# A change to a kernel

A Trainium2 kernel in raw Bass. Each change is traced through the code before it is run; then its result is given, and at the end why.

## The inputs

From the reference program:

~~~python
D_MODEL = 1024
BATCH = 1
SEQ = 256
DEPTH = 2
N_A = DEPTH // 2
N_B = DEPTH - N_A
N_DENSE = (DEPTH + 1) // 2
N_MOE = DEPTH // 2
N_MEM = 256
M_HEADS = 4
M_HEAD_DIM = 64
M_W = M_HEADS * M_HEAD_DIM
A_HEADS = 4
A_QK_DIM = 96
A_V_DIM = 192
A_CHUNK = 64
A_QK_W = A_HEADS * A_QK_DIM
A_V_W = A_HEADS * A_V_DIM
A_IN = 2 * A_QK_W + 2 * A_V_W + 2 * A_HEADS + M_W
MIX_A = A_V_W + M_W
B_HEADS = 6
Q_LORA = 384
KV_LORA = 256
QK_NOPE = 128
QK_ROPE = 64
V_HEAD = 128
B_QK_HEAD = QK_NOPE + QK_ROPE
B_IN = Q_LORA + M_W
MIX_B = B_HEADS * V_HEAD + M_W
ROPE_THETA = 10000.0
Q_BLOCK = 128
D_FF = 3584
N_EXPERTS = 8
TOP_K = 2
EPS = 1e-6
kernel_name = "yoco_mlstm_mla_memory_moe_block"
~~~

The reference program's inputs, by name, type and shape:

~~~text
x: float32 [1, 256, 1024]
mem: float32 [1, 256, 1024]
positions: int32 [1, 256]
a_norm: float32 [1, 1024]
a_w_in: float32 [1, 1024, 2568]
a_gate_bias: float32 [1, 8]
a_head_norm: float32 [1, 768]
a_w_out: float32 [1, 1024, 1024]
b_norm: float32 [1, 1024]
b_w_in: float32 [1, 1024, 640]
b_q_a_norm: float32 [1, 384]
b_w_uq: float32 [1, 384, 1152]
b_q_head_norm: float32 [1, 192]
b_w_out: float32 [1, 1024, 1024]
kv_norm: float32 [1024]
w_dkv: float32 [1024, 320]
kv_a_norm: float32 [256]
w_ukv: float32 [256, 1536]
k_head_norm: float32 [192]
mem_norm: float32 [2, 1024]
mem_w_kv: float32 [2, 1024, 512]
mem_q_norm: float32 [2, 64]
mem_k_norm: float32 [2, 64]
ffn_norm: float32 [2, 1024]
dense_w_gate_up: float32 [1, 1024, 7168]
dense_w_down: float32 [1, 3584, 1024]
moe_router: float32 [1, 1024, 8]
moe_w_gate_up: float32 [1, 8, 1024, 7168]
moe_w_down: float32 [1, 8, 3584, 1024]
~~~

## The kernel

This version passes the check below. Parts that the changes do not touch are left out, as marked.

~~~python
from contextlib import ExitStack
import numpy as np
import concourse.bass as bass
from concourse import mybir
ALU = mybir.AluOpType
ACT = mybir.ActivationFunctionType
AX = mybir.AxisListType
F32 = mybir.dt.float32
FR = mybir.dt.float32r
I32 = mybir.dt.int32
U32 = mybir.dt.uint32
P = 128
# ... lines 13 to 19 left out
def build(nc, T, out):
    SEQ, D = T["x"].shape[1:]
    NT = SEQ // P
# ... lines 23 to 37 left out
    FF = T["dense_w_down"].shape[1]
# ... lines 39 to 52 left out
    HD = D // 2
# ... lines 54 to 60 left out
    FB = 2 * P
    NB = FF // FB
    PER = 3 * NB
    W = 2 * FB
    FFN = [("gu", 0, 0), ("gu", 0, 1)]
    for b in range(1, NB):
        FFN += [("gu", b, 0), ("gu", b, 1), ("dn", b - 1, 0)]
    FFN.append(("dn", NB - 1, 0))
    assert NB % 2 == 0 and PER % SLOTS == 0 and PER % CUTS == 0 and len(FFN) == PER
# ... lines 70 to 77 left out
    def expert_parts(gu, dn, b, q):
        if q < 4:
            return [(cols(gu, g * FF + b * EB, g * FF + (b + 1) * EB)[:, 2 * q:2 * q + 2, :], slice(0, 2),
                     slice(g * EB, (g + 1) * EB)) for g in range(2)]
        f = 4 * b + 2 * (q - 4)
        return [(rows(dn)[:, f + kk:f + kk + 1, :], slice(kk, kk + 1), slice(0, D)) for kk in range(2)]
    def gu_item(b):
        return max(3 * b - 1, 0)
    def dn_item(b):
        return min(3 * b + 4, PER - 1)
    def ffn_parts(gu, dn, n):
        kind, b, h = FFN[n]
        if kind == "gu":
            return [(cols(gu, g * FF + b * FB, g * FF + (b + 1) * FB)[:, h * KH:(h + 1) * KH, :],
                     KH, slice(0, KH), slice(g * FB, (g + 1) * FB)) for g in range(2)]
        return [(rows(dn)[:, 2 * b + kk:2 * b + kk + 1, :], 2, slice(kk, kk + 1), slice(0, D)) for kk in range(2)]
    FFN0 = len(stream)
# ... lines 95 to 115 left out
    with ExitStack() as ctx:
# ... lines 117 to 119 left out
        def S(name):
            if name not in sems:
                sems[name] = ctx.enter_context(nc.semaphore(name))
            return sems[name]
        PS = ctx.enter_context(nc.psum_tensor("PS", [P, 8, 512], F32))
# ... lines 125 to 148 left out
        before = sb("before", [P, P])
# ... lines 150 to 182 left out
        def carve(at, *shape):
            n = int(np.prod(shape))
            v = arena[:, at:at + n]
            if len(shape) == 1:
                return v
            names = "abcd"[:len(shape)]
            return v.rearrange(f"p ({' '.join(names)}) -> p {' '.join(names)}",
                               **{c: s for c, s in zip(names, shape)})
        xflat = xn[:, :, :].rearrange("p a b -> p (a b)")
        tflat = xT[:, :, :].rearrange("p a b -> p (a b)")
        memS = tflat.rearrange("p (t d) -> p t d", t=NT)
        mqS = tflat[:, 0:512].rearrange("p (t n) -> p t n", t=NT)
        mqT = tflat[:, 512:1024].rearrange("p (a s) -> p a s", a=2)
        A0 = 4096
        grow = arena[0:NG, A0:A0 + P]
        qN = carve(A0, NT, aqw)
        kN = carve(A0 + NT * aqw, NT, aqw)
        og = carve(A0, NT, avw)
        qT = carve(5632, AH, SEQ)
        kT = carve(6656, AH, SEQ)
        VW = AV + 1
        v1 = carve(7680, NT, AH, VW)
        kS = carve(9224, NT, MW)
        gS = carve(9736, NT, 2 * AH)
        gat = xflat[0:AH, 0:8 * SEQ].rearrange("p (a b) -> p a b", a=8)
        gi, gf, gt, glf, gG, ga, gM, gone = (gat[:, r] for r in range(8))
        gm, gem = gf, gt
        gneg_hi, gneg_lo = gatr[0:AH, 3], gatr[0:AH, 7]
        gN = sb("gN", [P, 2, NT, AH])
        den = sb("den", [P, NT * AH])
        Dm = mix[:, :, :].rearrange("p a b -> p (a b)")[:, 0:AH * 384].rearrange("p (a b) -> p a b", a=AH)
        PmT = xflat[:, 0:AH * 384].rearrange("p (a b) -> p a b", a=AH)
        mP = xn[:, :, :].rearrange("p a (h m) -> p a h m", h=MH)
# ... lines 216 to 221 stand in the diff
        qF = carve(0, NT * BH, QKH)
        kTn = carve(2304, BH, SEQ)
        kTr = arena[0:ROPE, 3840:3840 + BH * SEQ].rearrange("p (h s) -> p h s", h=BH)
        kF = carve(5376, NT * BH, NOPE)
        kR = carve(6912, NT * BH, ROPE)
        zS = carve(7680, NT, KVL + ROPE)
        cqS = carve(8320, NT, QL)
        qR = xflat[:, 2 * D - NT * BH * ROPE:2 * D].rearrange("p (c n) -> p c n", n=ROPE)
        mqS1 = carve(9088, NT, MW)
        mqT1 = carve(9600, 2, SEQ)
        qTn = xT[:, 0:BH, :]
        qTr = xflat[0:ROPE, 0:BH * SEQ].rearrange("p (h s) -> p h s", h=BH)
        tmp = xflat[:, 0:NT * BH * ROPE].rearrange("p (c n) -> p c n", n=ROPE)
        krot = rot[:, 0:2].rearrange("p a t n -> p (a t n)").rearrange("p (t n) -> p t n", t=NT)
        sqF, ksq, qsq = xflat, arena[:, 2304:2304 + NT * BH * NOPE], carve(7680, NT, BH, QKH)
        vF = mix[:, :, 0:BH * VH].rearrange("p t (h b) -> p t h b", b=VH)
        Pb = carve(5376, BH, 384)
        PT = carve(0, BH, 384)
        o = 2 * NT * FB
        Sx = carve(o, NT, CAP); o += NT * CAP
        tok_f = carve(o, NT); o += NT
        gate, gate_next = carve(o, 1)[0:CAP], carve(o + 1, 1)[0:CAP]; o += 2
        xe_ = slice(0, CAP)
        NC = PASSES * NE
        iota = carve(o, CAP); o += CAP
        iotai = arena[:, o:o + CAP].bitcast(I32); o += CAP
        m8 = carve(o, NT, 8); o += NT * 8
        idxf = carve(o, NT, 8); o += NT * 8
        idx8 = arena[:, o:o + NT * 8].bitcast(U32).rearrange("p (a b) -> p a b", a=NT); o += NT * 8
        oh1 = carve(o, NT, NE); o += NT * NE
        oh2 = carve(o, NT, NE); o += NT * NE
        picked = carve(o, NT + 1, NE); o += (NT + 1) * NE
        first_slot = carve(o, CAP); o += CAP
# ... lines 255 to 306 left out
            t = tile[:, 0:groups(name)]
            if len(v.shape) == 4:
                t = t.rearrange("p (a b) -> p a b", a=v.shape[1])
            return t
        def sq_of(name):
            v = nview[name][0]
            n = int(np.prod(v.shape[1:]))
            if name in ("mq0", "mk0"):
                base = tflat[:, 1024:1024 + n]
            elif name == "mq1":
                base = xflat[:, 0:n]
            else:
                at = {"hm": 5632, "mk1": 5632 + NT * avw}[name]
                base = arena[:, at:at + n]
            if len(v.shape) == 4:
                return base.rearrange("p (a b c) -> p a b c", a=v.shape[1], b=v.shape[2])
            return base.rearrange("p (a b) -> p a b", a=v.shape[1])
        def bcast(ap, n):
            return bass.AP(ap.tensor, ap.offset, [list(d) for d in ap.ap] + [[0, n]])
        gcol = {}
        at = 0
        for name, n in (("a_norm", KD), ("b_norm", KD), ("kv_norm", KD), ("mem0", KD), ("mem1", KD), ("ffn0", KD),
                        ("ffn1", KD), ("head", avw // P), ("q_a", QL // P), ("kv_a", KVL // P),
                        ("memq0", 1), ("memq1", 1), ("memk0", 1), ("memk1", 1), ("kh", 1), ("qh", 1)):
            gcol[name] = at
            at += n
        assert at == NG
        block = ctx.enter_context(nc.Block())
        PLACED = [(half, t) for half in range(2) for t in range(NT)]
        KQT = [("k", rope, g) for rope in (False, True) for g in range(BH // 2)] + [("q", rope, g) for g in range(BH // 2) for rope in (False, True)]
        KQB = (4, 5, 6, 7, 4, 5, 2, 3, 6, 7, 4, 5)
        PTB = [6, 7, 3, 6, 7]
        X1B = (2, 3, 4, 5)
        def gu_bank(b):
# ... lines 341 to 346 stand in the diff
        def count(r, per_block, const):
            return const if r is None else r * (2 * per_block) + const
        def upto(i, per_expert, const):
            return i * per_expert + const
        def cut_item(b):
            return {0: [3], 1: [5]}.get(b, [n for n in (3 * b + 1, 3 * b + 2) if n < PER])
        def next_item(b):
            return 4 if b == 0 else 3 * b + 3
        W0 = stream[0][1].shape[2]
        FIRST = [slice(part * 2 * W0, (part + 1) * 2 * W0) for part in range(2)]
        def front_cut(n):
            w = int(np.prod(stream[n][1].shape[1:]))
            h, j = place[n], n % CUTS
            src, hi, lo = ring[:, h * SLOT:h * SLOT + w], whi[:, j, 0:w], wlo[:, j, 0:w]
            name = stream[n][0]
            of = {"memkv0": "mem0", "memkv1": "mem1", "dkv": "kv_norm", "cq": "b_norm", "mq": "b_norm"}
            part, half = name.split(".") if "." in name else (name, 0)
            if part not in of:
                return [(src, hi, lo, None)]
            nk = stream[n][1].shape[1]
            k0, g = w // nk, gcol[of[part]] + int(half) * KH
            return [(src[:, k * k0:(k + 1) * k0], hi[:, k * k0:(k + 1) * k0], lo[:, k * k0:(k + 1) * k0], gains[:, g + k:g + k + 1])
                    for k in range(nk)]
        def over(ap, n):
            dims = [list(d) for d in ap.ap]
            return bass.AP(ap.tensor, ap.offset, dims[:1] + [[0, n]] + dims[1:])
        MIXB = {"a": (2, 3, 0, 3), "b": (3, 0, 1, 1)}
        MIXN = {"a": (0, 1, 2, 3), "b": (1, 2, 3, 0)}
        def expert_bank(i, b):
            return 6 if is_first(i) and b == 1 else 0
        def expert_slot(i, b, q):
            m = expert_item(i, b, q)
            return m, (E0 + m) % SLOTS, (ECUT + m) % CUTS
# ... lines 380 to 383 left out
        def through(name):
            return item[name] + 1
        @block.sync
        def _(sp):
# ... lines 388 to 414 left out
            for n, (name, view) in enumerate(stream):
# ... lines 416 to 418 left out
                if view is None:
                    fill_ffn(place[n], T["dense_w_gate_up"][0], T["dense_w_down"][0], n - FFN0)
# ... lines 421 to 467 left out
            for n, (half, t) in enumerate(PLACED):
                sp.wait_ge(S("x_sum"), 10 + n)
                cols_ = slice(half * HD, (half + 1) * HD)
                sp.dma_start(out[0][t * P:(t + 1) * P, cols_], xres[:, t, cols_]).then_inc(S("rows_out"), 16)
# ... lines 472 to 581 left out
        def _(act):
# ... lines 583 to 596 left out
                        act.wait_ge(S(f"mem_in{g}"), 16)
                    if name == "x0":
                        act.wait_ge(S(f"x_in{g}"), 16)
                    if name in SUMMED:
                        act.wait_ge(S("x_sum"), SUMMED[name][g])
                    last = nc.scalar.activation(junk[:, g * w:(g + 1) * w], v[:, g], ACT.Square, scale=float(w) ** -0.5, accum_out=sums(name)[:, g:g + 1])
                last.then_inc(S("sums"), 1)
            def y_out():
                nc.scalar.activation(ys, PS[0:CAP, 4:6, :].rearrange("p a n -> p (a n)"), ACT.Copy, scale=gate[:, 0:1]).then_inc(S("y_out"), 1)
            def x_high(i):
                if is_first(i):
                    for half, (there, done) in enumerate((("half_gathered", "half_xhi"), ("gathered", "xhi_ready"))):
                        act.wait_ge(S(there), 1)
                        nc.scalar.activation(xhi[:, half * KH:(half + 1) * KH, xe_], PS[:, 6 + half, 0:KH * CAP].rearrange("p (k n) -> p k n", n=CAP),
                                             ACT.Copy).then_inc(S(done), 1)
                    return
                act.wait_ge(S("gathered"), i + 1)
                nc.scalar.activation(xhi[:, :, xe_], PS[:, 6:8, 0:4 * CAP].rearrange("p a (k n) -> p a k n", n=CAP),
                                     ACT.Copy).then_inc(S("xhi_ready"), 1)
            def hi_of(n, r=None):
                act.wait_ge(S("through"), count(r, 3, FFN0 + n - CUTS + 1))
                h = place[FFN0 + n]
                act.wait_ge(S(f"slot_full{h}"), count(r, 16, filled_at[FFN0 + n]))
                nc.scalar.activation(whi[:, (FFN0 + n) % CUTS, :], ring[:, h * SLOT:(h + 1) * SLOT], ACT.Copy).then_inc(S("highs"), 1)
            def block(b, r=None):
                for n in cut_item(b):
                    hi_of(n, r)
                act.wait_ge(S("through"), count(r, 3, FFN0 + gu_item(b) + 2))
                for t in range(NT):
                    last = nc.scalar.activation(sil[:, t], PS[:, gu_bank(b) + t, 0:FB], ACT.Silu, scale=rx[:, t:t + 1])
                last.then_inc(S("silu"), 1)
                if next_item(b) < PER:
                    hi_of(next_item(b), r)
# ... lines 630 to 636 stand in the diff
                with act.Fori(0, len(REST)) as r:
                    for b in (2, 3):
                        block(b, r)
                for b in (NB - 2, NB - 1):
                    block(b)
            def expert_hi(i, b, q):
                m, h, j = expert_slot(i, b, q)
                act.wait_ge(S("through"), upto(i, PERE, NS + m - CUTS + 1))
                act.wait_ge(S(f"slot_full{h}"), upto(i, EXPERT_FILLS, BASE_FILLS[h] + 32 * (m // SLOTS + 1)))
                nc.scalar.activation(whi[:, j, :], ring[:, h * SLOT:(h + 1) * SLOT], ACT.Copy).then_inc(S("highs"), 1)
            def hidden_high(n):
                act.wait_ge(S("h_turned"), n)
                nc.scalar.activation(hhiE, PS[:, 3, 0:4 * CAP].rearrange("p (c s) -> p c s", c=4), ACT.Copy).then_inc(S("h_high"), 1)
            def expert(i, last=False):
                first = is_first(i)
                for b in range(NBE):
                    if b == 0 and not first:
                        expert_hi(i, 0, 0)
                        expert_hi(i, 0, 1)
                    if b > 0 or not first:
                        expert_hi(i, b, 2)
                        hidden_high(i * NBE + (NB + b))
                    if b == 1 and not first:
                        y_out()
                    expert_hi(i, b, 3)
                    if b > 0 or not first:
                        expert_hi(i, b, 4)
                        expert_hi(i, b, 5)
                    else:
                        expert_hi(i, 1, 0)
                    act.wait_ge(S("through"), upto(i, PERE, NS + expert_item(i, b, 3) + 1))
                    nc.scalar.activation(silE, PS[0:CAP, expert_bank(i, b), :], ACT.Silu).then_inc(S("silu"), 1)
                    if b < NBE - 1:
# ... lines 670 to 684 left out
            def mem_turned(l, tb):
                for b in range(2):
                    act.wait_ge(S("mem_pt"), 4 * l + 2 * b + 1)
                    nc.scalar.activation(mPT[:, b, 0:2].rearrange("p h m q -> p (h m q)"), PS[:, tb + 2 * b, :],
                                         ACT.Copy).then_inc(S("mem_pt_even"), 1)
            def front_hi(n):
                if n >= CUTS:
                    act.wait_ge(S("through"), n - CUTS + 1)
                act.wait_ge(S(f"slot_full{place[n]}"), filled_at[n])
                for src, hi, _, gain in front_cut(n):
                    last = nc.scalar.activation(hi, src, ACT.Copy, scale=1.0 if gain is None else gain)
                last.then_inc(S("highs"), 1)
            def split_high(turned, done, gain_name, turn, bank, pair):
                act.wait_ge(S(turned), turn + 1)
                for k in (2 * pair, 2 * pair + 1):
                    s = k_gain(gain_name, k)
                    last = nc.scalar.activation(xhi[:, k, :], PS[:, bank, (k % 2) * SEQ:(k % 2 + 1) * SEQ], ACT.Copy,
                                                scale=1.0 if s is None else s)
                last.then_inc(S(done), 1)
            def memory_keys(l):
                act.wait_ge(S("through"), through(f"memkv{l}.1"))
                act.wait_ge(S("scaled"), nidx["mem"] + 1)
                for t in range(NT):
                    nc.scalar.activation(kS[:, t], PS[:, t, 0:MW], ACT.Copy, scale=rm[:, t:t + 1]).then_inc(S("kS"), 1)
# ... lines 709 to 712 left out
            def out_gate(half):
                act.wait_ge(S("through"), through(f"o{half}.1"))
# ... lines 715 to 719 left out
            nc.scalar.activation(table[:, :], ones[0:1, 0:1], ACT.Copy)
# ... lines 721 to 723 left out
            nc.scalar.activation(whi[:, 0, FIRST[0]], ring[:, FIRST[0]], ACT.Copy).then_inc(S("first_high"), 1)
            act.wait_ge(S(f"slot_full{place[0]}"), filled_at[0])
            nc.scalar.activation(whi[:, 0, FIRST[1]], ring[:, FIRST[1]], ACT.Copy).then_inc(S("highs"), 1)
# ... lines 727 to 733 left out
            for b in range(4):
                act.wait_ge(S("mem_t"), b + 1)
                nc.scalar.activation(memhi[:, 2 * b:2 * b + 2, :].rearrange("p a s -> p (a s)"), PS[:, b, :], ACT.Copy).then_inc(S("mem_high"), 1)
            front_hi(3)
            act.wait_ge(S("through"), through("gmq.1"))
            act.wait_ge(S("scaled"), nidx["x0"] + 1)
            for t in range(NT):
                last = nc.scalar.activation(gS[:, t], PS[:, 4 + t, 0:2 * AH], ACT.Copy, scale=rx[:, t:t + 1])
# ... lines 742 to 744 left out
            for t in range(NT):
                last = nc.scalar.activation(mqS[:, t], PS[:, 4 + t, 2 * AH:2 * AH + MW], ACT.Copy, scale=rx[:, t:t + 1])
# ... lines 747 to 754 left out
            act.wait_ge(S("through"), through("q.1"))
            for t in range(NT):
                last = nc.scalar.activation(qN[:, t], PS[:, 6 + t, 0:aqw], ACT.Copy, scale=rx[:, t:t + 1])
# ... lines 758 to 765 left out
            for b in range(2):
                last = nc.scalar.activation(qT[0:AQ, 2 * b:2 * b + 2, :], PS[0:AQ, 6 + b, :].rearrange("p (h s) -> p h s", h=2), ACT.Copy)
# ... lines 768 to 814 left out
            def spread(dst, banks, w, r, sem):
                for t in range(NT):
                    last = nc.scalar.activation(dst[:, t], PS[:, banks[t], 0:w], ACT.Copy, scale=r[:, t:t + 1])
                last.then_inc(S(sem), 1)
            def latent_high(turned, done, dst, banks, gain):
                act.wait_ge(S(turned), 1)
                for k in range(dst.shape[1]):
                    last = nc.scalar.activation(dst[:, k, :], PS[:, banks[k // 2], (k % 2) * SEQ:(k % 2 + 1) * SEQ], ACT.Copy,
# ... lines 823 to 826 left out
            def keys_values(g, banks):
                act.wait_ge(S("through"), through(f"ukv{g}"))
                for t in range(NT):
                    src = PS[:, banks[t], :].rearrange("p (h a n) -> p h a n", h=2, a=2)
                    nc.scalar.activation(kF4[:, t, 2 * g:2 * g + 2], src[:, :, 0], ACT.Copy, scale=rkv[:, t:t + 1])
                    last = nc.scalar.activation(vF[:, t, 2 * g:2 * g + 2], src[:, :, 1], ACT.Copy, scale=rkv[:, t:t + 1])
                last.then_inc(S("kv_out"), 1)
            def queries(g, banks):
                act.wait_ge(S("through"), through(f"uq{g}"))
                for t in range(NT):
                    last = nc.scalar.activation(qF4[:, t, 2 * g:2 * g + 2], PS[:, banks[t], 0:QW].rearrange("p (h n) -> p h n", h=2), ACT.Copy,
# ... lines 838 to 842 left out
            for pair in range(4):
                act.wait_ge(S("x2_t"), pair + 1)
                nc.scalar.activation(xhi[:, 2 * pair:2 * pair + 2, :].rearrange("p a s -> p (a s)"), PS[:, pair, :], ACT.Copy).then_inc(S("x2_high"), 1)
# ... lines 846 to 849 left out
            act.wait_ge(S("through"), through("dkv.1"))
# ... lines 851 to 859 left out
            act.wait_ge(S("through"), through("cq.1"))
# ... lines 861 to 865 left out
            act.wait_ge(S("through"), through("mq.0"))
# ... lines 867 to 891 left out
            def turned_out(u):
# ... lines 893 to 895 left out
                nc.scalar.activation(dst[:, 2 * g:2 * g + 2, :], PS[0:n, KQB[u], :].rearrange("p (h s) -> p h s", h=2), ACT.Copy,
# ... lines 897 to 912 left out
            def weights_out(u, n):
                act.wait_ge(S("att_pt"), u + 1)
                nc.scalar.activation(PT.rearrange("p a b -> p (a b)")[:, 512 * u:512 * u + n], PS[:, PTB[u], 0:n],
                                     ACT.Copy).then_inc(S("att_pt_act"), 1)
# ... lines 917 to 929 left out
            def x3_out(t, turned):
                act.wait_ge(S("x3_t"), turned)
                nc.scalar.activation(xT[:, 0:KH, t * P:(t + 1) * P], PS[:, 2 * t, :].rearrange("p (k n) -> p k n", n=P),
                                     ACT.Copy).then_inc(S("x3_even"), 1)
# ... lines 934 to 950 left out
            for q in (4, 5):
                m = q - 6
                h = (E0 + m) % SLOTS
                act.wait_ge(S("through"), more * (NE * PERE) + (NE * PERE + NS + m - CUTS + 1))
                act.wait_ge(S(f"slot_full{h}"), more * (NE * EXPERT_FILLS) + (NE * EXPERT_FILLS + BASE_FILLS[h]) + 32 * (m // SLOTS + 1))
                nc.scalar.activation(whi[:, (ECUT + m) % CUTS, :], ring[:, h * SLOT:(h + 1) * SLOT], ACT.Copy).then_inc(S("highs"), 1)
                if q == 4:
                    act.wait_ge(S("h_turned"), more * (NE * NBE) + (NE * NBE + NB))
                    nc.scalar.activation(xhi[:, 0:4, xe_], PS[:, 3, 0:4 * CAP].rearrange("p (c s) -> p c s", c=4), ACT.Copy).then_inc(S("h_high"), 1)
            for half in range(2):
                act.wait_ge(S("y_last"), half + 1)
                nc.scalar.activation(ys[:, half * HD:(half + 1) * HD], PS[0:CAP, 4 + half, :], ACT.Copy, scale=gate[:, 0:1]).then_inc(S("y_half"), 1)
        @block.tensor
        def _(pe):
# ... lines 965 to 994 left out
            def project(name, banks, xh, xl, turned=None):
                nk, w = stream[item[f"{name}.0"]][1].shape[1:]
                for half in range(KD // nk):
                    n = item[f"{name}.{half}"]
                    j = n % CUTS
                    parts = [(half * KH + kk, t, slice(t * P, (t + 1) * P), slice(kk * w, (kk + 1) * w)) for kk in range(nk) for t in range(NT)]
# ... lines 1001 to 1022 left out
                    last.then_inc(S("through"), 1)
# ... lines 1024 to 1045 left out
            def project_mixed(name, turned, order, r, t, half=None):
                n, i = item[f"{name}{r}"], order.index(r)
                j, x_ = n % CUTS, slice(t * P, (t + 1) * P)
                for group in (range(2),) if half is None else ((0,), (1,)):
                    parts = [(PS[:, 4 + 2 * t + hh, :], 2 * r + kk, slice(kk * D + hh * HD, kk * D + (hh + 1) * HD), kk)
                             for kk in range(2) for hh in group]
                    pe.wait_ge(S(f"{turned}_high"), i + 1)
                    pe.wait_ge(S("highs"), n + 1)
                    for out_, k, c, kk in parts:
                        mm(out_, lhsT=xhi[:, k, x_], rhs=whi[:, j, c], start=(i == 0 and kk == 0), stop=False)
                    pe.wait_ge(S("lows"), n + 1)
                    for out_, k, c, kk in parts:
                        mm(out_, lhsT=xhi[:, k, x_], rhs=wlo[:, j, c], start=False, stop=False)
                    pe.wait_ge(S(f"{turned}_low"), i + 1)
                    for out_, k, c, kk in parts:
                        last = mm(out_, lhsT=xlo[:, k, x_], rhs=whi[:, j, c], start=False, stop=(i == 3 and kk == 1))
# ... lines 1062 to 1064 left out
            def latent_part(name, banks, xh, xl, ready):
# ... lines 1066 to 1068 left out
                parts = [(t, k, slice(t * P, (t + 1) * P), slice(k * w, (k + 1) * w)) for t in range(NT) for k in range(nk)]
# ... lines 1070 to 1077 left out
                last.then_inc(S("through"), 1)
# ... lines 1079 to 1169 left out
            pe.wait_ge(S("og"), 1)
            project("o1", (2, 3), xhi, xlo)
            pe.wait_ge(S("h_out"), 1)
            mem_attention(0, memkT[:, 0], mqT, 4)
            project("memkv1", (0, 1), memhi, memlo)
            mem_turn(0, 4)
            pe.wait_ge(S("og"), 2)
            pe.wait_ge(S("hm_gated"), 1)
            turn_mixed("a", "mix_t", 0)
            turn_mixed("a", "mix_t", 1)
            pe.wait_ge(S("kS"), 2 * NT)
            pe.wait_ge(S("memv"), 2)
            mem_attention_out(0, 1)
            turn_mixed("a", "mix_t", 2)
            for r in range(2):
                for t in range(NT):
                    last = project_mixed("aout", "mix", MIXN["a"], r, t)
                last.then_inc(S("through"), 1)
            pe.wait_ge(S("scaled"), nidx["mk1"] + 1)
            turn_memory(kS, 2).then_inc(S("memk_t"), 1)
            pe.wait_ge(S("mixed"), 1)
            turn_mixed("a", "mix_t", 3)
            project_mixed("aout", "mix", MIXN["a"], 2, 0)
            project_mixed("aout", "mix", MIXN["a"], 3, 0).then_inc(S("projected"), 1)
            project_mixed("aout", "mix", MIXN["a"], 2, 1).then_inc(S("through"), 1)
            pe.wait_ge(S("memkT"), 2)
            pe.wait_ge(S("x_sum"), 1)
            for pair in range(4):
                turn_pair(xres, 2 * pair, 0, X1B[pair])
            project_mixed("aout", "mix", MIXN["a"], 3, 1, "projected").then_inc(S("through"), 1)
            for pair in range(4):
                pe.wait_ge(S("x_sum"), 2 + pair // 2)
                turn_pair(xres, 2 * pair, 1, X1B[pair]).then_inc(S("x1_t"), 1)
            def three(out_, xh, xl, wh, wl, first, last):
                mm(out_, lhsT=xh, rhs=wh, start=first, stop=False)
                mm(out_, lhsT=xh, rhs=wl, start=False, stop=False)
                return mm(out_, lhsT=xl, rhs=wh, start=False, stop=last)
            def gate_up(b, r=None, between=None):
                for h in range(2):
                    if h == 1 and between:
                        between()
                    n = gu_item(b) + h
                    j = (FFN0 + n) % CUTS
                    if b == 0:
                        parts = [(k, h * KH + k, t, slice(t * P, (t + 1) * P)) for k in range(KH) for t in range(NT)]
                        pe.wait_ge(S("highs"), FFN0 + n + 1)
                        for k, kx, t, x_ in parts:
                            if k % 2 == 0 and t == 0:
                                pe.wait_ge(S("x1_high"), kx // 2 + 1)
                            mm(PS[:, t, :], lhsT=xhi[:, kx, x_], rhs=whi[:, j, k * W:(k + 1) * W], start=(kx == 0), stop=False)
                        pe.wait_ge(S("lows"), FFN0 + n + 1)
                        for k, kx, t, x_ in parts:
                            mm(PS[:, t, :], lhsT=xhi[:, kx, x_], rhs=wlo[:, j, k * W:(k + 1) * W], start=False, stop=False)
                        for k, kx, t, x_ in parts:
                            if k % 2 == 0 and t == 0:
                                pe.wait_ge(S("x1_low"), kx // 2 + 1)
                            last = mm(PS[:, t, :], lhsT=xlo[:, kx, x_], rhs=whi[:, j, k * W:(k + 1) * W], start=False, stop=(kx == KD - 1))
                        last.then_inc(S("through"), 1)
                        continue
                    pe.wait_ge(S("lows"), count(r, 3, FFN0 + n + 1))
                    for k in range(KH):
                        for t in range(NT):
                            x_ = slice(t * P, (t + 1) * P)
                            last = three(PS[:, gu_bank(b) + t, :], xhi[:, h * KH + k, x_], xlo[:, h * KH + k, x_], whi[:, j, k * W:(k + 1) * W],
                                         wlo[:, j, k * W:(k + 1) * W], h == 0 and k == 0, h == 1 and k == KH - 1)
                    last.then_inc(S("through"), 1)
            def down(b, r=None, tiles=range(NT)):
                n = dn_item(b)
                pe.wait_ge(S("lows"), count(r, 3, FFN0 + n + 1))
                j = (FFN0 + n) % CUTS
                pe.wait_ge(S("h_low"), count(r, 1, b + 1))
                if b == NB - 1:
                    for t, hh in ((0, 0), (0, 1), (1, 0), (1, 1)):
                        for kk in range(2):
                            c0, x_ = kk * D + hh * HD, slice(t * P, (t + 1) * P)
                            last = three(PS[:, 4 + 2 * t + hh, :], xhi[:, kk, x_], xlo[:, kk, x_], whi[:, j, c0:c0 + HD],
                                         wlo[:, j, c0:c0 + HD], False, kk == 1)
                        if t + hh == 1:
                            last.then_inc(S("projected"), 1)
                    last.then_inc(S("through"), 1)
                    return
                for kk in range(2):
                    for t in tiles:
                        for hh in range(2):
                            c0, x_ = kk * D + hh * HD, slice(t * P, (t + 1) * P)
                            last = three(PS[:, 4 + 2 * t + hh, :], hhi[:, kk, x_], hlo[:, kk, x_], whi[:, j, c0:c0 + HD],
                                         wlo[:, j, c0:c0 + HD], b == 0 and kk == 0, b == NB - 1 and kk == 1)
                if NT - 1 in tiles:
                    last.then_inc(S("through"), 1)
            def turn_hidden(b, r=None):
                pe.wait_ge(S("h_ready"), count(r, 1, b + 1))
                for kk in range(2):
                    for t in range(NT):
                        last = tr(PS[:, turn_bank(b), kk * SEQ + t * P:kk * SEQ + (t + 1) * P], hn[:, t, kk * P:(kk + 1) * P])
# ... lines 1264 to 1280 stand in the diff
            down(NB - 2, tiles=(1,))
            down(NB - 1)
            pe.wait_ge(S("x_sum"), 4)
            for pair in range(4):
                turn_pair(xres, 2 * pair, 0, pair)
            for pair in range(4):
                pe.wait_ge(S("x_sum"), 5 + pair // 2)
                turn_pair(xres, 2 * pair, 1, pair).then_inc(S("x2_t"), 1)
            project("dkv", (4, 5), xhi, xlo, "x2")
            project("cq", (6, 7), xhi, xlo)
            pe.wait_ge(S("zS"), 1)
            turn_latent(zS, 2, (2,), "ckv_t")
            project("mq", (0, 1), xhi, xlo)
            pe.wait_ge(S("cqS"), 1)
            turn_latent(cqS, 3, (4, 5), "cq_t")
            latent_part("ukv0", (6, 7), hhi, hlo, "ckv_low")
            pe.wait_ge(S("mqS"), 2)
            latent_part("ukv1", (0, 1), hhi, hlo, "ckv_low")
            latent_part("ukv2", (2, 3), hhi, hlo, "ckv_low")
            pe.wait_ge(S("scaled"), nidx["mq1"] + 1)
            pe.wait_ge(S("cq_low"), 1)
            turn_memory(mqS1, 4).then_inc(S("mq_t"), 1)
            pe.wait_ge(S("kv_out"), 1)
            latent_part("uq0", (6, 7), xhi, xlo, "cq_low")
            pe.wait_ge(S("kv_out"), 3)
            mem_attention(1, memkT[:, 1], mqT1, 0)
            latent_part("uq1", (4, 5), xhi, xlo, "cq_low")
            pe.wait_ge(S("q_out"), 1)
            latent_part("uq2", (6, 7), xhi, xlo, "cq_low")
            def turn_kq(u):
                who, rope, g = KQT[u]
                for h in (2 * g, 2 * g + 1):
                    for t in range(NT):
                        c = t * BH + h
# ... lines 1315 to 1394 left out
            project_mixed("bout", "mixb", BORDER, 3, 1).then_inc(S("through"), 1)
# ... lines 1396 to 1400 left out
            last.then_inc(S("through"), 1)
            project_mixed("bout", "mixb", BORDER, 1, 0)
            project_mixed("bout", "mixb", BORDER, 2, 0).then_inc(S("projected"), 1)
            project_mixed("bout", "mixb", BORDER, 1, 1).then_inc(S("through"), 1)
# ... lines 1405 to 1418 left out
            project_mixed("bout", "mixb", BORDER, 2, 1, "projected").then_inc(S("through"), 1)
# ... lines 1420 to 1452 left out
            def expert_cut(i, b, q, j, parts):
# ... lines 1454 to 1457 left out
                if b == 0 and q == 0:
# ... lines 1459 to 1468 left out
                    last.then_inc(S("through"), 1)
# ... lines 1470 to 1477 left out
                last.then_inc(S("through"), 1)
            def expert_gate_up(i, b, between=None):
                for q in range(4):
                    if q == 1 and between:
                        between()
                    _, _, j = expert_slot(i, b, q)
                    expert_cut(i, b, q, j, [
                        (PS[0:CAP, expert_bank(i, b) + g, :], xhi[:, 2 * q + kk, xe_], xlo[:, 2 * q + kk, xe_], kk * D + g * EB, q == 0 and kk == 0,
                         q == 3 and kk == 1) for kk in range(2) for g in range(2)])
            def expert_down(i, b, f, between=None):
                for q in (4, 5):
                    if q == 5 and between:
                        between()
                    _, _, j = expert_slot(i, b, q)
                    expert_cut(i, b, q, j, [
                        (PS[0:CAP, 4 + hh, :], hhiE[:, 2 * (q - 4) + kk, :], hloE[:, 2 * (q - 4) + kk, :], kk * D + hh * HD,
                         f == 0 and q == 4 and kk == 0, f == NBE - 1 and q == 5 and kk == 1) for kk in range(2) for hh in range(2)])
            def turn_expert(n):
                pe.wait_ge(S("h_ready"), n)
                for c in range(4):
                    last = tr(PS[:, 3, c * CAP:(c + 1) * CAP], hnE[:, c * P:(c + 1) * P])
                last.then_inc(S("h_turned"), 1)
# ... lines 1500 to 1503 left out
            def expert(i, last=False):
                first = is_first(i)
                for b in range(NBE):
                    expert_gate_up(i, b, (lambda: turn_expert(NB + 1)) if first and b == 1 else None)
# ... lines 1508 to 1510 left out
                    if b > 0:
                        if not first and b == 1:
                            pe.wait_ge(S("y_out"), i)
                        pe.wait_ge(S("h_low"), i * NBE + (NB + b))
                        if last and b == NBE - 1:
                            expert_down(i, b, b - 1, between=lambda: turn_expert(i * NBE + (NB + NBE)))
                            continue
                        expert_down(i, b, b - 1)
                    elif not first:
                        pe.wait_ge(S("h_low"), i * NBE + NB)
                        expert_down(i, 0, NBE - 1)
                    if b > 0 or not first:
                        turn_expert(i * NBE + (NB + b + 1))
# ... lines 1524 to 1527 left out
            pe.wait_ge(S("h_low"), more * (NE * NBE) + (NE * NBE + NB))
            for q, halves in ((4, (0, 1)), (5, (0,)), (5, (1,))):
                pe.wait_ge(S("lows"), more * (NE * PERE) + (NE * PERE + ECUT + q - 5))
                j = (ECUT + q - 6) % CUTS
                for hh in halves:
                    for kk in range(2):
                        c, c0 = 2 * (q - 4) + kk, kk * D + hh * HD
# ... lines 1535 to 1540 left out
                pe.wait_ge(S("y_half"), half + 1)
                mm(PS[:, (6, 7, 0, 1)[n], :], lhsT=Sx[0:CAP, t, :], rhs=ys[:, half * HD:(half + 1) * HD], start=True, stop=True).then_inc(S("y_last"), 1)
        @block.vector
        def _(dve):
            v = nc.vector
            chain = [0]
            def then(ins):
                chain[0] += 1
                ins.then_inc(S("dve_step"), 1)
                dve.wait_ge(S("dve_step"), chain[0])
            def norm(name, meanwhile=None):
                e, (src, dst, w), g = nidx[name], nview[name], groups(name)
                dst = src if dst is None else dst
                if name not in OWN_SUMS:
                    dve.wait_ge(S("squares"), squares_no[name])
                    v.tensor_reduce(shaped(sums(name), name), sq_of(name), AX.X, ALU.add).then_inc(S("sums"), 1)
                if meanwhile:
                    meanwhile()
                dve.wait_ge(S("rstds"), e + 1)
                if name in KEPT:
                    v.tensor_copy(KEPT[name][:, :], rstd[:, e % 2, 0:g]).then_inc(S("scaled"), 1)
                    return
                last = v.tensor_tensor(dst, src, bcast(shaped(rstd[:, e % 2, :], name), w), ALU.mult)
                last.then_inc(S("scaled"), 1)
            def lo_of(n, r=None):
                dve.wait_ge(S("highs"), count(r, 3, FFN0 + n + 1))
                h, j = place[FFN0 + n], (FFN0 + n) % CUTS
                v.tensor_tensor(wlo[:, j, :], ring[:, h * SLOT:(h + 1) * SLOT], whi[:, j, :].bitcast(F32),
                                ALU.subtract).then_inc(S("lows"), 1)
            def block(b, r=None):
                for n in cut_item(b):
                    lo_of(n, r)
                dve.wait_ge(S("silu"), count(r, 1, b + 1))
                for t in range(NT):
# ... lines 1575 to 1586 stand in the diff
                    block(b)
                with dve.Fori(0, len(REST)) as r:
                    for b in (2, 3):
                        block(b, r)
                for b in (NB - 2, NB - 1):
                    block(b)
            def expert_lo(i, b, q):
                m, h, j = expert_slot(i, b, q)
                dve.wait_ge(S("highs"), upto(i, PERE, ECUT + m + 1))
                v.tensor_tensor(wlo[:, j, :], ring[:, h * SLOT:(h + 1) * SLOT], whi[:, j, :].bitcast(F32),
                                ALU.subtract).then_inc(S("lows"), 1)
            def hidden_low(n):
                dve.wait_ge(S("h_high"), n)
                v.tensor_tensor(hloE, PS[:, 3, 0:4 * CAP].rearrange("p (c s) -> p c s", c=4), hhiE.bitcast(F32),
                                ALU.subtract).then_inc(S("h_low"), 1)
            def gates():
                dve.wait_ge(S("gate2_exp"), 1)
                then(v.tensor_scalar(gt2[:, 4:6], gt2[:, 2:4], 1.0, None, ALU.add))
                then(v.reciprocal(gt2[:, 6:8], gt2[:, 4:6]))
                then(v.tensor_tensor(gt2[:, 8:10], gt2[:, 6:8], gt2[:, 2:4], ALU.mult))
                ends = [list(d) for d in ranks.ap]
                both = bass.AP(oh1.tensor, oh1.offset, ends[:1] + [[NT * NE, 2], [NE, NT], [1, NE]])
                then(v.tensor_tensor(hits, both, bass.AP(ranks.tensor, ranks.offset, ends[:1] + [[0, 2], [NE, NT], [1, NE]]), ALU.mult))
                then(v.tensor_reduce(place_at[:, 0].rearrange("p (c t) -> p c t", c=2), hits, AX.X, ALU.add))
                then(v.tensor_scalar(place_at[:, 1], place_at[:, 0], float(CAP), float((NE - 1) * CAP), ALU.is_ge, ALU.mult))
                then(v.tensor_tensor(place_at[:, 2], place_at[:, 0], place_at[:, 1], ALU.add))
                then(v.scalar_tensor_tensor(out=place_at[:, 1].rearrange("p (c t) -> p c t", c=2), in0=bass.AP(idxf.tensor, idxf.offset, ends[:1] + [[1, 2], [NE, NT]]),
                                            scalar=float(CAP), in1=place_at[:, 2].rearrange("p (c t) -> p c t", c=2), op0=ALU.mult, op1=ALU.add))
                then(v.tensor_copy(place_i, place_at[:, 1]))
                v.tensor_copy(pay[:, :, :, 0], gt2[:, 6:10].rearrange("p (c t) -> p c t", c=2))
                for w in (1, 2):
                    last = v.tensor_copy(pay[:, :, :, w], over(tok_f, 2))
                last.then_inc(S("gates"), 1)
            def next_dispatch(i, last):
# ... lines 1621 to 1637 left out
            def gathered(i):
                if is_first(i):
                    for half, (there, done) in enumerate((("half_xhi", "half_xlo"), ("xhi_ready", "xlo_ready"))):
                        dve.wait_ge(S(there), 1)
                        ks = slice(half * KH, (half + 1) * KH)
# ... lines 1643 to 1648 left out
            def expert(i, last=False):
                first = is_first(i)
                for b in range(NBE):
# ... lines 1652 to 1654 left out
                    if b > 0 or not first:
                        expert_lo(i, b, 2)
                        hidden_low(i * NBE + (NB + b))
# ... lines 1658 to 1663 left out
                    dve.wait_ge(S("silu"), i * NBE + (NB + b + 1))
                    v.tensor_tensor(hnE, PS[0:CAP, expert_bank(i, b) + 1, :], silE, ALU.mult).then_inc(S("h_ready"), 1)
# ... lines 1666 to 1723 left out
            def values_out(half, banks):
                dve.wait_ge(S("through"), through(f"v{half}.1"))
# ... lines 1726 to 1791 left out
            dve.wait_ge(S("through"), through("k.1"))
# ... lines 1793 to 1858 left out
            dve.wait_ge(S("through"), through("aout3"))
# ... lines 1860 to 1894 left out
            dve.wait_ge(S("through"), FFN0 + PER)
# ... lines 1896 to 2060 left out
            dve.wait_ge(S("through"), through("bout2"))
# ... lines 2062 to 2106 left out
            for q in (4, 5):
# ... lines 2108 to 2112 left out
                if q == 4:
                    dve.wait_ge(S("h_high"), more * (NE * NBE) + (NE * NBE + NB))
# ... lines 2115 to 2139 left out
~~~

## The check

Each version is built for the chip and then run in the instruction-level simulator with its race detector on. The run must end, and the outputs must be finite and agree with the reference within bounds. A version can fail by a data race, a semaphore race, a deadlock, NaN or inf, wrong values, a read of memory that it has not written, or a refusal by the build. The simulator fills memory that was never written with NaN and refuses most reads of bytes that still belong to an earlier tile.

## Change 1, to the kernel above

~~~diff
--- before.py
+++ after.py
@@ -216,6 +216,7 @@
         mPT = xT[:, :, :].rearrange("p a b -> p (a b)").rearrange("p (t h m q) -> p t h m q", t=NT, h=MH, m=2)
         sil = carve(0, NT, FB)
         hn = carve(NT * FB, NT, FB)
+        hT = carve(4096, 2, SEQ)
         silE, hnE = carve(0, EB)[0:CAP], carve(NT * FB, EB)[0:CAP]
         hhiE, hloE = (h[:, :, :].rearrange("p a s -> p (a s)")[:, 0:4 * CAP].rearrange("p (c s) -> p c s", s=CAP)
                       for h in (hhi, hlo))
@@ -341,6 +342,8 @@
             return 2 if b == 1 else 0
         def turn_bank(b):
             return 0 if b == 0 else 3
+        def turned_hidden(b):
+            return PS[:, turn_bank(b), :].rearrange("p (a s) -> p a s", a=2) if b == NB - 1 else hT
         def hidden(b):
             return (xhi[:, 0:2, :], xlo[:, 0:2, :]) if b == NB - 1 else (hhi[:, :, :], hlo[:, :, :])
         REST = range(2, NB - 2, 2)
@@ -630,7 +633,9 @@
                 else:
                     front_hi(item["dkv.0"])
                 act.wait_ge(S("h_turned"), count(r, 1, b + 1))
-                nc.scalar.activation(hidden(b)[0], PS[:, turn_bank(b), :].rearrange("p (a s) -> p a s", a=2), ACT.Copy).then_inc(S("h_high"), 1)
+                if 0 < b < NB - 1:
+                    act.wait_ge(S("through"), count(r, 3, FFN0 + dn_item(b - 1) + 1))
+                nc.scalar.activation(hidden(b)[0], turned_hidden(b), ACT.Copy).then_inc(S("h_high"), 1)
             def dense():
                 for b in (0, 1):
                     block(b)
@@ -1264,17 +1269,14 @@
                 last.then_inc(S("h_turned"), 1)
             gate_up(0)
             pe.wait_ge(S("x1_low"), 4)
-            gate_up(1, between=lambda: turn_hidden(0))
+            gate_up(1)
             down(0)
-            turn_hidden(1)
             with pe.Fori(0, len(REST)) as r:
                 for b in (2, 3):
                     gate_up(b, r)
                     down(b - 1, r)
-                    turn_hidden(b, r)
             gate_up(NB - 2)
             down(NB - 3)
-            turn_hidden(NB - 2)
             gate_up(NB - 1)
             down(NB - 2, tiles=(0,))
             turn_hidden(NB - 1)
@@ -1575,12 +1577,20 @@
                     last = v.scalar_tensor_tensor(out=hn[:, t], in0=PS[:, gu_bank(b) + t, FB:2 * FB], scalar=rx[:, t:t + 1], in1=sil[:, t],
                                                   op0=ALU.mult, op1=ALU.mult)
                 last.then_inc(S("h_ready"), 1)
+                if b < NB - 1:
+                    dve.wait_ge(S("h_ready"), count(r, 1, b + 1))
+                    for i in range(4):
+                        for j in range(4):
+                            rows_, cols_ = slice(32 * i, 32 * i + 32), slice(32 * j, 32 * j + 32)
+                            last = v.transpose(hT[cols_].rearrange("p kk (t q s) -> p t kk q s", t=NT, q=4)[:, :, :, i, :],
+                                               hn[rows_].rearrange("p t (kk q f) -> p t kk q f", kk=2, q=4)[:, :, :, j, :])
+                    last.then_inc(S("h_turned"), 1)
                 if next_item(b) < PER:
                     lo_of(next_item(b), r)
                 else:
                     front_lo(item["dkv.0"])
                 dve.wait_ge(S("h_high"), count(r, 1, b + 1))
-                v.tensor_tensor(hidden(b)[1], PS[:, turn_bank(b), :].rearrange("p (a s) -> p a s", a=2), hidden(b)[0].bitcast(F32),
+                v.tensor_tensor(hidden(b)[1], turned_hidden(b), hidden(b)[0].bitcast(F32),
                                 ALU.subtract).then_inc(S("h_low"), 1)
             def dense():
                 for b in (0, 1):
~~~

### Trace

1. Hunks in order.
- Carve: `hT = carve(4096, 2, SEQ)`, arena columns 4096..4607.
- `turned_hidden(b)`: PSUM bank `turn_bank(b)` for b = NB-1, else `hT`.
- ACT block: new wait on `through` for 0 < b < NB-1; the copy source becomes `turned_hidden(b)`.
- PE: `turn_hidden` is removed for every block except NB-1. Each removed call held a wait on `h_ready` and a `h_turned` increment.
- DVE block: for b < NB-1, a self-wait on `h_ready`, 16 transposes `hn` -> `hT`, and a `h_turned` increment. The low subtraction reads `turned_hidden(b)`.

2. Space of `hT`. `sil` is 0..511 and `hn` is 512..1023, so `hT` does not meet them. Columns 4096 on held `grow`, `qN`, `kN` and `og`, which belong to the first layer. The dense phase comes after `dve.wait_ge(S("through"), through("aout3"))`, and PE is past the first-layer products there. `kTr` (3840..5375) belongs to the next layer. Some uses are in omitted lines, but nothing printed conflicts.

3. Transpose indices. `hn[32i+s, t, kk*128+32j+f]` is read with rows i and q = j, shape [32, 2, 2, 32]. The output is `hT[32j+f, kk, t*128+32i+s]`, also [32, 2, 2, 32]. The old PE form put block (kk, t) at `kk*SEQ + t*P`, which is the same layout. The Trainium skill gives the VectorE transpose as 32x32 blocks, SBUF to SBUF, so sixteen calls with four blocks each cover the 2x2x4x4 = 64 blocks. There is one input per instruction, so the two-input quadrant hazard does not arise. The operands appear legal, although the skill does not spell out the 4-D form.

4. Does DVE read `hn` before its own write has landed? `dve.wait_ge(S("h_ready"), count(r, 1, b + 1))` stands between them. For r = 0, b = 2 it asks for 3, and block 2's increment is the third. The vector engine page demands such a semaphore for same-engine read-after-write. Closed.

5. Overwrite of `hT`. ACT reads it before `h_high` b+1, and DVE waits for that count before its low subtraction. The next transposes follow on DVE. The subtraction's read of `hT` is ordered after the transposes through `h_turned`, then ACT, then `h_high`. Closed.

6. Two engines now increment `h_turned`: DVE for counts 1..NB-1, PE for NB. PE's last turn follows `down(NB-2, tiles=(0,))`, which waits `h_low` >= NB-1. That implies `h_high` NB-1, hence ACT's wait for `h_turned` NB-1. The increments are ordered and the wait values are unambiguous.

7. Overwrite of `hhi`. Formerly `turn_hidden(b)` came after `down(b-1)` on PE. The new wait replaces this: `dn_item(b-1)` = 3b+1. For b = 1 it asks for FFN0+5, and `down(0)` is item 4. For b = 2 it asks for FFN0+8, and `down(1)` is item 7. In trip r, `count` adds 6r, matching two blocks of three items. For b = NB-1 the target is `xhi[:, 0:2]`, still guarded by the PE turn after `gate_up(NB-1)`. Closed.

8. Can that wait deadlock? ACT in block 2 waits for `down(1)`. PE needs `lows` FFN0+8 (item 7, cut by `cut_item(2)` = [7, 8] at the block's start) and `h_low` 2 (block 1). Both precede the new wait. For b = 1, item 4 is `next_item(0)`, cut in block 0. No cycle.

9. The removed PE waits. `turn_hidden(b)` held `pe.wait_ge(S("h_ready"), count(r, 1, b + 1))`. `h_ready` b+1 is incremented after DVE has read `PS[:, gu_bank(b) + t, FB:2 * FB]`, and DVE had waited `silu` b+1, so ACT had also finished reading the gate half. The wait therefore also told PE that the gate/up banks were free. Does something else still say so?
- `gu_bank` is 2 for b = 1 and 0 otherwise. Blocks 0, 1, 2, 3 use banks (0,1), (2,3), (0,1), (0,1). Both blocks of each loop trip use banks 0 and 1.
- Block 1 does not share block 0's banks. Its bank 3 is no longer a turn destination at this point.
- Block 2 overwrites block 0's banks after `down(0)`, which waits `h_low` 1. That follows all reads of block 0. Closed.

10. Block 3 on block 2, r = 0. The PE order is now `gate_up(2)`, `down(1)`, `gate_up(3)`, `down(2)`.
- `gate_up(2)` is items 5 and 6; its end brings `through` to FFN0+7. ACT waits for that value and then runs Silu on `PS[:, 0 + t, 0:FB]`; DVE follows with the up half.
- `down(1)` waits `lows` FFN0+8 and `h_low` 2. Both are satisfied without block 2's reads.
- `gate_up(3)` half 0 is item `gu_item(3)` = 8 and waits `lows` >= FFN0+9. Item 8 is in `cut_item(2)` = [7, 8]. DVE does `lo_of(8)` before `dve.wait_ge(S("silu"), ...)`, and ACT does `hi_of(8)` before its Silu. This wait also says nothing about block 2's reads.
- The first `three(PS[:, 0, :], ..., h == 0 and k == 0, ...)` then writes bank 0 with start set, and bank 1 next. There is no other wait in `gate_up`.
Half 1 is item 9 = `next_item(2)`, whose `lo_of(9)` follows block 2's `hn` computation, so half 1 is ordered. Half 0 is not.

11. Could `down(1)` between them supply order by duration? It only supplies time. ACT and DVE are separate engines, and their reads of banks 0 and 1 after `through` FFN0+7 have no path to PE's item 8 writes. The PSUM page warns that a TensorE write and a VectorE or ScalarE access to one bank and quadrant need a semaphore guard. No such guard remains.

12. Later trips. In trip r = 1, block 4 writes banks 0 and 1 after `down(2)`, which waits `h_low` 3, i.e. block 2 only. Block 3's reads are unguarded, since item 11 is in `cut_item(3)` = [10, 11]. The same holds for `gate_up(NB - 2)` and `gate_up(NB - 1)`: each is preceded by a `down` that waits one block too early. The gap recurs throughout.

13. Weighing. The layout, `hT`, `hhi` and `h_turned` all hold, and no deadlock appears. The fault is the lost `h_ready` wait on PE: item 8's matmuls may overwrite banks 0 and 1 while ACT Silu and DVE multiply read block 2. This missing edge exists on every schedule, so the race detector should report it before any comparison of values. A lesser risk is a build refusal of the transpose operands. The forecast is a data race on PSUM banks 0/1.

Verdict before the run: it fails with a data race (chance of passing: 4 in 100).

### Result

The version failed with a data race.

~~~text
PsumBankConflict: PSUM bank conflict (core 0): PE WRITE(PS) and the earlier Activation READ(PS) both use PSUM bank 0, partitions 0-31, and nothing orders them: the earlier instruction is Activation instruction #128 and engine PE is only synchronized with Activation instructions through #127.
Prior Instruction I-2213 : ACT Activation wait:S[through]>=R[Activation_tmp_2210] out=[dt.float32@arena_set:[[10112, 128], [1, 256]]] in=[dt.float32@PS_set:[[4096, 128], [1, 256]], 0, dt.float32@rx_set:[[2, 128], [1, 1]], 0] func=ActivationFunctionType.Silu 
Current Instruction I-4392 :  PE Matmult wait:S[lows]>=R[PE_tmp_4389] out=[dt.float32@PS_set:[[4096, 128], [1, 512]]] in=[dt.float32r@whi_set:[[6144, 128], [1, 512]], dt.float32r@xhi_set:[[2048, 128], [1, 128]]] start_tensor_calc=True stop_tensor_calc=False tile_size=(128, 128) tile_position=(0, 0) 
~~~

## Trying a fix

Step 10 found it: PE I-4392 (start_tensor_calc, wait on lows) overwrites bank 0 against Silu I-2213, ACT #128, PE being synchronized only through #127. Each reused gate/up bank needs the previous block's h_ready; a wait inside gate_up also covers step 12's later blocks.

~~~diff
--- before.py
+++ after.py
@@ -1232,4 +1232,6 @@
                         last.then_inc(S("through"), 1)
                         continue
+                    if h == 0 and b > 1:
+                        pe.wait_ge(S("h_ready"), count(r, 1, b))
                     pe.wait_ge(S("lows"), count(r, 3, FFN0 + n + 1))
                     for k in range(KH):
~~~

h_ready b follows block b-1's Silu and DVE product, so both bank readers are done before half 0 writes. Trip r adds 2r, matching two increments per trip, and the tail waits 12 and 13. Block b-1 needs only earlier gate_up and down items, so no cycle appears. The transposes and hT stay on DVE. The remaining risk is a wrong block order in the transposes or a left-out user of hT's columns, both less likely than a pass. Chance of passing: 87 in 100.

The patched version passed the check.

The run confirms that this wait removes the race; the patched version was not run on a chip. The patch cures the fault and keeps the transposes on VectorE. "Each reused gate/up bank needs the previous block's h_ready" is false for block 2: it reuses block 0's banks, and `down(0)` already waits for `h_low` 1. There the patch asks for `h_ready` 2, an extra wait that the deleted `turn_hidden(1)` also made.

## Why change 1 failed

The deciding rule is the Trainium skill's PSUM page: guard each bank and quadrant by semaphore. Before the change, PE's `h_ready` wait inside `turn_hidden(b)` did so, because DVE raises that count only after its wait on `silu` and its own read. By that page an overlap on a chip raises `PSUM_COLLISION` and spoils reads, so a chip is exposed too (not run).

The trace in hindsight. The forecast of a data race was right. Step 10 decided it, with step 9 supplying the lost `h_ready` wait. The message confirms the ACT read; the DVE read in step 11 is unguarded by the same code, but no message names it. Step 2 rested partly on left-out lines for the placement of `hT`, and step 3 left the 4-D transpose form open. The patched version keeps both and passed, which settles them for the build and the simulator only. No second fault showed once the race was gone.

To carry over. When a step that waits on a semaphore is removed or moved to another engine, check what else that wait ordered on the engine that loses it, such as freeing PSUM banks that PE's next accumulation group overwrites, and compare it with the block number that each remaining wait really covers.
